# A change to a kernel

A Trainium2 kernel in Tile. Each change is traced through the code before it is run; then its result is given, and at the end why.

## The inputs

From the reference program:

~~~python
D_MODEL = 1024
BATCH = 1
SEQ = 256
DEPTH = 2
N_HEADS = 16
HEAD_DIM = D_MODEL // N_HEADS
N_KV_GROUPS = 4
HEADS_PER_GROUP = N_HEADS // N_KV_GROUPS
N_BRANCH = 3
CMP_LEN = 32
CMP_STRIDE = 16
CMP_HIDDEN = 4 * HEAD_DIM
SLC_LEN = 64
SLC_TOP_N = 16
WINDOW = 512
Q_BLOCK = 64
D_FF = 2816
CONV_WIDTH = 3
RMS_EPS = 1e-6
NEG_INF = -1e30
FORCE_SCORE = 1e30
kernel_name = "yoco_shortconv_nsa_macaron_trunk"
_drawn_inputs = setup_inputs
def setup_inputs(seed: int = 0) -> dict:
    key = jax.random.key(seed)
    ks = jax.random.split(key, 20)
    f32 = jnp.float32
    D = D_MODEL
    n_a = DEPTH // 2
    n_b = DEPTH - n_a
    kv_cols = N_BRANCH * 2 * N_KV_GROUPS * HEAD_DIM
    def dense(k, shape, fan_in):
        return jax.random.normal(k, shape, f32) * fan_in ** -0.5
    def small(k, shape, s):
        return jax.random.normal(k, shape, f32) * s
    return {
        "x": jax.random.normal(ks[0], (BATCH, SEQ, D), f32),
        "c": jax.random.normal(ks[1], (BATCH, D), f32),
        "ada_w": dense(ks[2], (DEPTH, D, 9 * D), D),
        "ada_b": small(ks[3], (DEPTH, 9 * D), 0.01),
        "norm_g": 1.0 + small(ks[4], (DEPTH, 3, 2, D), 0.05),
        "ffn_w_in": dense(ks[5], (DEPTH, 2, D, 2 * D_FF), D),
        "ffn_w_out": dense(ks[6], (DEPTH, 2, D_FF, D), D_FF),
        "a_w_in": dense(ks[7], (n_a, D, 3 * D), D),
        "a_conv": dense(ks[8], (n_a, CONV_WIDTH, D), CONV_WIDTH),
        "a_w_out": dense(ks[9], (n_a, D, D), D),
        "kv_norm_g": 1.0 + small(ks[10], (D,), 0.05),
        "kv_ada_w": dense(ks[11], (D, 2 * D), D),
        "kv_ada_b": small(ks[12], (2 * D,), 0.01),
        "kv_w": dense(ks[13], (D, kv_cols), D),
        "cmp_pos": small(ks[14], (2, CMP_LEN, HEAD_DIM), 0.1),
        "cmp_w1": dense(ks[15], (2, CMP_LEN * HEAD_DIM, CMP_HIDDEN), CMP_LEN * HEAD_DIM),
        "cmp_w2": dense(ks[16], (2, CMP_HIDDEN, HEAD_DIM), CMP_HIDDEN),
        "b_w_in": dense(ks[17], (n_b, D, N_HEADS * HEAD_DIM + N_BRANCH * N_HEADS), D),
        "b_w_out": dense(ks[18], (n_b, N_HEADS * HEAD_DIM, D), N_HEADS * HEAD_DIM),
    }
def setup_inputs(seed=0):
    import zlib
    import numpy as np
    out = dict(_drawn_inputs(seed))
    spreads = {}
    factors = {'ada_b': 2.838, 'kv_norm_g': 3.079, 'kv_ada_b': 8.0, 'cmp_pos': 9.158}
    for name, (base, spread) in spreads.items():
        noise = np.random.default_rng([zlib.crc32(name.encode()), seed]).standard_normal(out[name].shape)
        drawn = base * np.exp(spread * noise) if base else spread * noise
        out[name] = jnp.asarray(drawn.astype(out[name].dtype))
    for name, factor in factors.items():
        out[name] = (out[name] * factor).astype(out[name].dtype)
    return out
~~~

## The kernel

This version passes the check below.

~~~python
from contextlib import ExitStack
import numpy as np
import concourse.bass as bass
import concourse.tile as tile
from concourse import mybir
from concourse._compat import with_exitstack
F32 = mybir.dt.float32
F32R = mybir.dt.float32r
AF = mybir.ActivationFunctionType
OP = mybir.AluOpType
AX = mybir.AxisListType
D = 1024
S = 256
KC = 8
FC = 22
NH = 16
EPS = 1e-6
ADA = [(1, 0, 2), (4, 3, 5), (7, 6, 8), (10, 9, None), (19, 18, 11), (13, 12, 14), (16, 15, 17)]
class Trunk:
    RAW = 3
    UNITS = 6
    GEM = 3
    RATE_IN = (1.8, 1.5, 1.5, 1.5)
    RATE_OUT = (0.81, 0.75, 0.57, 0.75)
    RATE_0 = 0.7
    RATE_HEAD = 0.85
    RATE_CONV = 0.6
    RATE_OP = 0.0
    RATE_Q = 1.5
    def __init__(self, ctx, tc, aps, last_stage=6):
        self.tc, self.nc, self.a, self.last_stage = tc, tc.nc, aps, last_stage
        self.const = ctx.enter_context(tc.tile_pool(name="const", bufs=1))
        self.wp = ctx.enter_context(tc.tile_pool(name="wp", bufs=1))
        self.tmp = ctx.enter_context(tc.tile_pool(name="tmp", bufs=2))
        self.ps = ctx.enter_context(tc.tile_pool(name="ps", bufs=1, space=bass.MemoryType.PSUM))
        self.gem = ExitStack()
        self.gp = self.gem.enter_context(tc.tile_pool(name="gp", bufs=1))
        self.big = ctx.enter_context(ExitStack())
        ctx.enter_context(tc.manual_schedule())
    def w_init(self):
        a = self.a
        b = []
        for l in range(2):
            for s in range(2):
                if s == 1 and l == 0:
                    for p in range(4):
                        b += [(a["cu"][2 * p], 2), (a["cu"][2 * p + 1], 2), (a["bb"][p], 2)]
                    b += [(a["ao"][i], 2) for i in range(4)]
                if s == 1 and l == 1:
                    b += [(a["kvw"][i], 2) for i in range(6)]
                    b += [(a["bq"][i], 2) for i in range(4)]
                    b += [(a["bg"], 1)]
                    b += [(a["bo"][i], 2) for i in range(4)]
                b += [(a["wi"][l, s, f], 2) for f in range(0 if l or s else 3, FC)]
                b += [(a["wo"][l, s, d], 2) for d in range(11)]
        self.blocks = b
        self.units = [(i, u) for i, (_, n) in enumerate(b) for u in range(n)]
        self.raw, self.spl = {}, {}
        self.n_dma = self.n_spl = self.n_use = 0
    def w_dma(self, upto):
        while self.n_dma < min(upto, len(self.blocks)):
            src, n = self.blocks[self.n_dma]
            t = self.wp.tile([128, 2048], F32, name="raw", bufs=self.RAW)
            self.nc.sync.dma_start(t[:, :1024 if n == 1 else 2048], src)
            self.raw[self.n_dma] = t
            self.n_dma += 1
    def w_split(self, upto):
        nc = self.nc
        while self.n_spl < min(upto, len(self.units)):
            i, u = self.units[self.n_spl]
            self.w_dma(i + 1)
            raw = self.raw[i]
            hi = self.wp.tile([128, 1024], F32R, name="whi", bufs=self.UNITS)
            lo = self.wp.tile([128, 1024], F32R, name="wlo", bufs=self.UNITS)
            r = raw[:, u * 1024:u * 1024 + 1024]
            nc.scalar.activation(hi, r, AF.Copy)
            nc.vector.tensor_sub(lo, r, hi.bitcast(F32))
            self.spl[self.n_spl] = (hi, lo)
            self.n_spl += 1
            if u == self.blocks[i][1] - 1:
                self.raw.pop(i)
                self.w_dma(i + 1 + self.RAW)
    def w_take(self):
        i = self.n_use
        self.w_split(i + 1)
        self.n_use += 1
        return self.spl.pop(i)
    def w_ahead(self, more=0):
        self.w_split(self.n_use + self.UNITS - 1 + more)
    def g_init(self):
        o = []
        for sub in range(7):
            sc, sh, gt = ADA[sub]
            o += [((sc, k), (sh, k)) for k in range(KC)]
            if gt is not None:
                o += [((gt, k), (gt, k + 1)) for k in range(0, KC, 2)]
        self.g_order = o
        self.g_raw = {}
        self.n_gd = self.n_g = 0
        self.credit = 0.0
        self.g_hold = False
        self.g_count = dict.fromkeys(range(20), 0)
        self.g_done = set()
    def g_dma(self, upto):
        while self.n_gd < min(upto, len(self.g_order)):
            t = self.gp.tile([128, 2, D], F32, name="graw", bufs=self.GEM)
            self.nc.sync.dma_start(t, self.a["ada"][self.n_gd])
            self.g_raw[self.n_gd] = t
            self.n_gd += 1
    def g_step(self, n=1):
        nc = self.nc
        for _ in range(n):
            if self.n_g >= 2 * len(self.g_order):
                return
            q, h = divmod(self.n_g, 2)
            self.g_dma(q + 1)
            m, k = self.g_order[q][h]
            w = self.g_raw[q][:, h, :]
            nc.vector.scalar_tensor_tensor(w, w, 1.0, self.sc, op0=OP.mult, op1=OP.mult,
                                           accum_out=self.mod[:, m, k:k + 1])
            self.n_g += 1
            if h == 1:
                self.g_raw.pop(q)
                if not self.g_hold:
                    self.g_dma(q + 1 + self.GEM)
            self.g_count[m] += 1
            if self.g_count[m] == KC and m > 1:
                self.g_fin(m, 0, KC)
    def g_fin(self, m, k0, k1):
        nc = self.nc
        v = self.mod[:, m, k0:k1]
        nc.vector.tensor_add(v, v, self.modb[:, m, k0:k1])
        if m >= 18:
            if m == 19:
                nc.vector.scalar_tensor_tensor(v, v, 1.0, self.kvg[:, k0:k1], op0=OP.add, op1=OP.mult)
        else:
            l, r = divmod(m, 9)
            s, p = divmod(r, 3)
            if p == 1:
                nc.vector.scalar_tensor_tensor(v, v, 1.0, self.ng[:, l, s, 0, k0:k1], op0=OP.add, op1=OP.mult)
            elif p == 2:
                nc.vector.scalar_tensor_tensor(v, v, 1.0 if s == 1 else 0.5, self.ng[:, l, s, 1, k0:k1],
                                               op0=OP.mult, op1=OP.mult)
        self.g_done.add(m)
    def g_need(self, m):
        while m not in self.g_done:
            self.g_step()
    def pump(self, rate, more=-1):
        self.w_ahead(more)
        self.gem_pump(rate)
    def gem_pump(self, rate):
        self.credit += rate
        while self.credit >= 1:
            self.g_step()
            self.credit -= 1
    def mm3(self, out, wh, wl, xh, xl, start, stop):
        mm = self.nc.tensor.matmul
        mm(out, wh, xh, start=start, stop=False, skip_group_check=True)
        mm(out, wh, xl, start=False, stop=False, skip_group_check=True)
        mm(out, wl, xh, start=False, stop=stop, skip_group_check=True)
    def proj(self, hh, hl, n=1, nc_=2, each=None, out=None):
        out = out or [self.ps.tile([128, 2, S], F32, name="gu", bufs=4) for _ in range(n)]
        per = 4 if nc_ == 2 else 8
        i0 = self.n_use
        self.w_split(i0 + n * KC // per)
        self.n_use += n * KC // per
        for k0 in range(0, KC, per):
            un = [self.spl.pop(i0 + b * (KC // per) + k0 // per) for b in range(n)]
            for k in range(k0, k0 + per):
                for b in range(n):
                    for c in range(nc_):
                        at = ((k - k0) * nc_ + c) * 128
                        sl = slice(at, at + 128)
                        self.mm3(out[b][:, c, :], un[b][0][:, sl], un[b][1][:, sl], hh[:, k, :], hl[:, k, :],
                                 k == 0 and c == 0, k == KC - 1)
            if each:
                each()
        return out
    def tiny(self, name):
        return self.tmp.tile([128, 2], F32, name=name)
    def inverse(self, s, name, late=False):
        nc = self.nc
        q, v, iv, y, p, r = (self.tiny(n + name) for n in ("q", "v", "iv", "y", "p", "r"))
        nc.vector.tensor_scalar(v, s, 1.0 / D, EPS, op0=OP.mult, op1=OP.add)
        if late:
            nc.scalar.activation(q, v, AF.Sqrt)
        else:
            nc.scalar.activation(q, s, AF.Sqrt, bias=self.eps, scale=1.0 / D)
        nc.vector.reciprocal(iv, v)
        nc.vector.reciprocal(y, q)
        nc.vector.scalar_tensor_tensor(p, q, 0.5, iv, op0=OP.mult, op1=OP.mult)
        nc.vector.scalar_tensor_tensor(r, y, 0.5, p, op0=OP.mult, op1=OP.add)
        return r, iv
    def spread(self, r, tag):
        o = self.ps.tile([128, S], F32, name=tag, bufs=4 if tag == "gu" else 2)
        for h in range(2):
            self.nc.tensor.transpose(o[:, h * 128:h * 128 + 128], r[:, h:h + 1].to_broadcast([128, 128]), self.ident)
        return o
    def colsum(self, o, v, start, stop):
        for h in range(2):
            self.nc.tensor.matmul(o[:, h:h + 1], v[:, h * 128:h * 128 + 128], self.ones[:, 0:1],
                                  start=start and h == 0, stop=stop and h == 1, skip_group_check=True)
    def sum_x(self):
        nc = self.nc
        acc = self.tmp.tile([128, S], F32, name="sx", bufs=1)
        for k in range(KC):
            if k == 0:
                nc.scalar.activation(acc, self.x[:, k, :], AF.Square)
            else:
                q = self.tmp.tile([128, S], F32, name="e", bufs=12)
                nc.scalar.activation(q, self.x[:, k, :], AF.Square)
                nc.vector.tensor_add(acc, acc, q)
        self.sx_acc = acc
    def sum_x_fin(self):
        o = self.ps.tile([128, 2], F32, name="st", bufs=2)
        self.colsum(o, self.sx_acc, True, True)
        self.nc.vector.tensor_copy(self.sx, o)
    def make_t(self, k, ma, R):
        t = self.tmp.tile([128, S], F32, name="e", bufs=12)
        self.nc.vector.scalar_tensor_tensor(t, self.x[:, k, :], self.mod[:, ma, k:k + 1], R, op0=OP.mult, op1=OP.mult)
        return t
    def make_hi(self, k, mb, t, hh):
        self.nc.scalar.activation(hh[:, k, :], t, AF.Identity, bias=self.mod[:, mb, k:k + 1])
    def make_lo(self, k, mb, t, hh, hl):
        self.nc.vector.scalar_tensor_tensor(hl[:, k, :], t, self.mod[:, mb, k:k + 1], hh[:, k, :].bitcast(F32),
                                            op0=OP.add, op1=OP.subtract)
    def post_init(self, mg):
        self.mg = mg
        self.acc = {}
    def post_chunk(self, d, y):
        nc = self.nc
        st = {}
        for n in ("yy", "zz", "xz"):
            if d == 0:
                self.acc[n] = st[n] = self.tmp.tile([128, S], F32, name="a_" + n, bufs=1)
            else:
                st[n] = self.tmp.tile([128, S], F32, name="e", bufs=12)
        z = self.z[:, d, :]
        nc.scalar.activation(st["yy"], y, AF.Square)
        nc.scalar.activation(z, y, AF.Copy, scale=self.mod[:, self.mg, d:d + 1])
        nc.scalar.activation(st["zz"], y, AF.Square, scale=self.mod[:, self.mg, d:d + 1])
        nc.vector.tensor_mul(st["xz"], z, self.x[:, d, :])
        if 0 < d < KC - 1:
            for n in ("yy", "zz", "xz"):
                nc.vector.tensor_add(self.acc[n], self.acc[n], st[n])
        self.lastst = st
    def post_mid(self):
        yy = self.ps.tile([128, 2], F32, name="st", bufs=2)
        o = self.ps.tile([128, 4], F32, name="st", bufs=2)
        self.cs = {"yy": yy, "zz": o[:, 0:2], "xz": o[:, 2:4]}
        self.colsum(yy, self.acc["yy"], True, False)
    def post_finish(self, nxt, keep=False):
        nc = self.nc
        mm = nc.tensor.matmul
        cs = self.cs
        if nxt:
            self.colsum(cs["zz"], self.acc["zz"], True, False)
            self.wave = [self.ps.tile([128, 2, S], F32, name="gu", bufs=4) for _ in range(nxt[4])]
        self.colsum(cs["yy"], self.lastst["yy"], False, True)
        x, z = self.x, self.z
        if nxt:
            self.colsum(cs["xz"], self.acc["xz"], False, False)
            self.colsum(cs["zz"], self.lastst["zz"], False, False)
            self.colsum(cs["xz"], self.lastst["xz"], False, True)
        r, iv = self.inverse(cs["yy"], "1", True)
        R = self.spread(r, "gu")
        rz = {}
        def do_rz(k):
            if k < KC:
                rz[k] = self.tmp.tile([128, S], F32, name="e", bufs=12)
                nc.vector.tensor_mul(rz[k], z[:, k, :], R)
        def do_x(k):
            if k < KC:
                nc.vector.tensor_add(x[:, k, :], x[:, k, :], rz.pop(k))
        if not nxt:
            do_rz(0)
            for k in range(KC):
                do_rz(k + 1)
                do_x(k)
                nc.sync.dma_start(self.a["out"][:, k, :], x[:, k, :])
            return
        ma, mb, hh, hl = nxt[:4]
        a1, w, a2, a3 = (self.tiny(n) for n in ("a1", "wx", "a2", "a3"))
        nc.vector.tensor_mul(a1, iv, cs["zz"])
        nc.vector.scalar_tensor_tensor(a2, r, 2.0, cs["xz"], op0=OP.mult, op1=OP.mult)
        nc.vector.tensor_add(w, a1, self.sx)
        nc.vector.tensor_add(a3, a2, w)
        r2, _ = self.inverse(a3, "2")
        R2 = self.spread(r2, "y")
        do_rz(0)
        do_x(0)
        for k in range(KC):
            t = self.make_t(k, ma, R2)
            if k:
                self.make_hi(k, mb, t, hh)
                do_x(k + 1)
                do_rz(k + 2)
                self.make_lo(k, mb, t, hh, hl)
            else:
                nc.vector.tensor_scalar(hh[:, 0, :], t, self.mod[:, mb, 0:1], None, op0=OP.add)
                do_rz(1)
                self.make_lo(k, mb, t, hh, hl)
                do_x(1)
                do_rz(2)
            if k == 3 and nxt[4] == 3:
                self.w_ahead(1)
        if keep:
            self.R2 = self.tmp.tile([128, S], F32, name="R2", bufs=1)
            nc.scalar.activation(self.R2, R2, AF.Copy)
    def silu_table(self):
        t = self.tmp.tile([128, 1], F32, name="tbl")
        self.nc.scalar.activation(t, self.eps, AF.Silu)
    def sqrt_table(self):
        t = self.tmp.tile([128, 1], F32, name="tbl")
        self.nc.scalar.activation(t, self.eps, AF.Sqrt)
    def ffn(self, ia, fresh_x, nxt, kv=False):
        nc = self.nc
        hh, hl = self.hh, self.hl
        n = (0, 6, 9, 15).index(ia)
        if ia in (0, 15):
            hp = self.swap("hp")
            self.Hh = hp.tile([128, FC, S], F32R, name="Hh")
            self.Hl = hp.tile([128, FC, S], F32R, name="Hl")
        H, L = self.Hh, self.Hl
        hf = {}
        def evac_a(f, b):
            sg = self.tmp.tile([128, S], F32, name="e", bufs=12)
            hf[f] = self.tmp.tile([128, S], F32, name="e", bufs=12)
            nc.scalar.activation(sg, b[:, 0, :], AF.Silu)
            nc.vector.tensor_mul(hf[f], b[:, 1, :], sg)
        def evac_b(f):
            t = hf.pop(f)
            nc.scalar.activation(H[:, f, :], t, AF.Copy)
            nc.vector.tensor_sub(L[:, f, :], t, H[:, f, :].bitcast(F32))
        wave = self.proj(hh, hl, 3, out=self.wave) if ia else self.wave
        self.w_split(self.n_use + 3)
        self.g_dma(self.n_g // 2 + self.GEM)
        self.silu_table()
        if fresh_x:
            self.sum_x()
        pend = list(enumerate(wave))
        for f in range(3, FC):
            b = self.proj(hh, hl)[0]
            for q in pend:
                evac_a(*q)
                if f == 3:
                    evac_b(q[0])
            rate = self.RATE_IN[n] if ia or f > 8 else self.RATE_0
            self.gem_pump(rate / 2)
            self.w_ahead(-1)
            self.gem_pump(rate / 2)
            if f > 3:
                evac_b(f - 1)
            if fresh_x and f == 4:
                self.sum_x_fin()
            pend = [(f, b)]
        self.g_need(ia + 2)
        self.post_init(ia + 2)
        prev = None
        i = 0
        for d in range(8):
            y = self.ps.tile([128, S], F32, name="y", bufs=2)
            for f in range(FC):
                if i % 8 == 0:
                    wh, wl = self.w_take()
                sl = slice(i % 8 * 128, i % 8 * 128 + 128)
                self.mm3(y, wh[:, sl], wl[:, sl], H[:, f, :], L[:, f, :], f == 0, f == FC - 1)
                i += 1
                if f == 2:
                    if d == 0:
                        evac_a(*pend[0])
                        evac_b(FC - 1)
                        self.sqrt_table()
                    if prev:
                        self.post_chunk(*prev)
                        prev = None
                if i % 8 == 0:
                    self.pump(self.RATE_OUT[n] if d < 7 else 0, 0)
                if d == 7 and f == 13:
                    self.post_mid()
                if kv and f in (8, 16) and d < 4:
                    self.g_need(18)
                    k = 2 * d + f // 16
                    t = self.make_t(k, 19, self.R2)
                    self.make_hi(k, 18, t, hh)
                    self.make_lo(k, 18, t, hh, hl)
            prev = (d, y)
            if d == 5 and nxt:
                self.g_need(nxt[0])
                self.g_need(nxt[1])
        if kv:
            self.att_init()
            nxt = nxt and (*nxt, self.mh, self.ml, 1)
        self.post_chunk(*prev)
        self.post_finish(nxt, ia == 6)
    def conv(self, ia, nxt):
        nc = self.nc
        hh, hl = self.hh, self.hl
        H, L = self.Hh, self.Hl
        V = {}
        def gate(dc, b):
            cs = self.tmp.tile([128, S], F32, name="e", bufs=12)
            v = self.tmp.tile([128, 2 + S], F32, name="v", bufs=1)
            nc.scalar.activation(cs, b[:, 0, :], AF.Copy)
            nc.vector.memset(v[:, :2], 0.0)
            nc.vector.tensor_mul(v[:, 2:], b[:, 1, :], cs)
            y1 = self.tmp.tile([128, S], F32, name=("a_yy", "a_zz", "a_xz")[dc % 3], bufs=1)
            nc.vector.tensor_scalar(y1, v[:, 2:], self.cw[:, 2, dc:dc + 1], None, op0=OP.mult)
            nc.vector.scalar_tensor_tensor(y1, v[:, 1:1 + S], self.cw[:, 1, dc:dc + 1], y1, op0=OP.mult, op1=OP.add)
            nc.vector.scalar_tensor_tensor(y1, v[:, :S], self.cw[:, 0, dc:dc + 1], y1, op0=OP.mult, op1=OP.add)
            V[dc] = y1
        def out(p, b):
            m = [self.tmp.tile([128, S], F32, name="e", bufs=12) for _ in range(2)]
            for c in range(2):
                nc.vector.tensor_mul(m[c], b[:, c, :], V.pop(2 * p + c))
            for c in range(2):
                nc.scalar.activation(H[:, 2 * p + c, :], m[c], AF.Copy)
            return lambda: [nc.vector.tensor_sub(L[:, 2 * p + c, :], m[c], H[:, 2 * p + c, :].bitcast(F32))
                            for c in range(2)]
        def evac(i, b):
            p, q = divmod(i, 3)
            return gate(2 * p + q, b) if q < 2 else out(p, b)
        wave = self.proj(hh, hl, 3, out=self.wave)
        self.w_split(self.n_use + 3)
        self.sum_x()
        pend = list(enumerate(wave))
        for i in range(3, 12):
            b = self.proj(hh, hl)[0]
            then = [evac(*q) for q in pend]
            if i < 11:
                self.gem_pump(self.RATE_CONV)
            self.w_ahead(-1)
            for f in then:
                if f:
                    f()
            if i == 5:
                self.sum_x_fin()
            pend = [(i, b)]
        out(3, b)()
        self.sqrt_table()
        self.g_need(ia + 2)
        self.out_proj(H, L, ia + 2, nxt)
    def out_proj(self, H, L, mg, nxt):
        self.post_init(mg)
        prev = None
        i = 0
        for d in range(KC):
            y = self.ps.tile([128, S], F32, name="y", bufs=2)
            wh, wl = self.w_take()
            if prev:
                self.post_chunk(*prev)
            for k in range(KC):
                sl = slice(k * 128, k * 128 + 128)
                self.mm3(y, wh[:, sl], wl[:, sl], H[:, k, :], L[:, k, :], k == 0, k == KC - 1)
            self.pump(self.RATE_OP if d < 7 else 0, 0)
            if d == 5:
                self.g_need(nxt[0])
                self.g_need(nxt[1])
            prev = (d, y)
        self.post_mid()
        self.post_chunk(*prev)
        self.post_finish(nxt)
    def swap(self, name):
        self.big.close()
        return self.big.enter_context(self.tc.tile_pool(name=name, bufs=1))
    def att_init(self):
        nc, a = self.nc, self.a
        ap = self.ap = self.swap("ap")
        self.mh = ap.tile([128, KC, S], F32R, name="mh")
        self.ml = ap.tile([128, KC, S], F32R, name="ml")
        self.cst = ap.tile([128, a["cst"].shape[1]], F32, name="cst")
        nc.sync.dma_start(self.cst, a["cst"])
        self.w2 = ap.tile([128, 2, 192], F32, name="w2")
        nc.sync.dma_start(self.w2, a["w2"])
        cs = self.cst
        self.dist = cs[:, 0:256]
        self.biasc = cs[:, 256:768]
        self.rmask = cs[:, 768:776]
        self.someok = cs[:, 776:778]
        self.zb = self.z.rearrange("p k t -> p (k t)")
        self.KT = ap.tile([128, 2, 2, S], F32, name="KT")
        self.VN = ap.tile([128, 2, 2, S], F32, name="VN")
    def kv_proj(self):
        nc = self.nc
        hh, hl = self.hh, self.hl
        self.T2 = T2 = self.ap.tile([128, 2, 4, S], F32, name="q")
        self.g_hold = True
        left = 2 * self.n_gd - self.n_g
        for e in range(2):
            b = self.proj(hh, hl, out=self.wave[:1] if e == 0 else None)[0]
            kc = self.z[:, 2 * e:2 * e + 2, :]
            nc.scalar.activation(kc, b, AF.Copy)
            v = T2[:, e].rearrange("p (a h) t -> p a h t", h=2)
            nc.sync.dma_start(v[0:64, :, 0, :], kc[0:64])
            nc.sync.dma_start(v[0:64, :, 1, :], kc[64:128])
            nc.sync.dma_start(v[64:128, :, 0, 0:S - 1], kc[0:64, :, 1:])
            nc.sync.dma_start(v[64:128, :, 1, 0:S - 1], kc[64:128, :, 1:])
            self.w_ahead(-1)
            self.g_step(left // 3)
        self.w1 = []
        for br in range(2):
            b = self.proj(hh, hl)[0]
            nc.scalar.activation(self.KT[:, br], b, AF.Copy)
            self.w_ahead(-1)
            if br == 0:
                self.g_step(left - left // 3 * 2)
                self.w1_dma(3)
                self.sum_x()
        self.bT = [self.blocks_of(0), self.blocks_of(1)]
        for br in range(2):
            un = [self.w_take(), self.w_take()]
            for t in range(2):
                o = self.ps.tile([128, S], F32, name="y", bufs=2)
                ts = slice(t * 128, t * 128 + 128)
                for k in range(KC):
                    wh, wl = un[k // 4]
                    ws = slice(k % 4 * 256, k % 4 * 256 + 256)
                    mm = nc.tensor.matmul
                    mm(o, hh[:, k, ts], wh[:, ws], start=k == 0, stop=False)
                    mm(o, hl[:, k, ts], wh[:, ws], start=False, stop=False)
                    mm(o, hh[:, k, ts], wl[:, ws], start=False, stop=k == KC - 1)
                nc.scalar.activation(self.VN[:, t, br, :], o, AF.Copy)
            self.w_ahead(-1)
            if br == 0:
                self.sum_x_fin()
    def w1_dma(self, n):
        for i in range(len(self.w1), n):
            t = self.gp.tile([128, 2048], F32, name="graw", bufs=self.GEM)
            self.nc.sync.dma_start(t, self.a["w1"][i])
            self.w1.append(t)
    def blocks_of(self, e):
        at = 1024 * (1 - e)
        bT = self.zb[:, at:at + 960].rearrange("p (j g n) -> p j g n", j=16, g=4)
        for g in range(4):
            src = self.T2[:, e, g, :]
            ov = bass.AP(tensor=src.tensor, offset=src.offset, ap=[list(src.ap[0]), [2, 16], [16, 15]])
            self.nc.vector.tensor_add(bT[:, :, g, :], ov, self.pos[:, e, :, None].to_broadcast([128, 16, 15]))
        return bT
    def compress_a(self):
        nc = self.nc
        self.hid = []
        for e in range(2):
            bT = self.bT[e]
            o = self.ps.tile([128, S], F32, name="y", bufs=2)
            for i in range(2):
                w = self.w1[2 * e + i]
                for j in range(8):
                    jj = i * 8 + j
                    nc.tensor.matmul(o[:60], bT[:, jj].rearrange("p g n -> p (g n)"), w[:, j * 256:j * 256 + 256],
                                     start=jj == 0, stop=jj == 15)
                self.w1_dma(4)
            hd = self.tmp.tile([128, S], F32, name="e", bufs=12)
            nc.scalar.activation(hd[:60], o[:60], AF.Gelu_apprx_tanh)
            self.hid.append(hd)
        self.g_hold = False
        self.g_dma(self.n_g // 2 + self.GEM)
    def compress_b(self, q):
        nc = self.nc
        mm = nc.tensor.matmul
        hT = []
        for e in range(2):
            o = self.ps.tile([128, 2, 60], F32, name="st", bufs=2)
            for i in range(2):
                nc.tensor.transpose(o[:, i, :], self.hid[e][:60, i * 128:i * 128 + 128], self.ident[:60, :60])
            t = self.tmp.tile([128, 2, 60], F32, name="e", bufs=12)
            nc.vector.tensor_copy(t, o)
            hT.append(t)
        q(1)
        kp = self.ps.tile([128, 60], F32, name="st", bufs=2)
        for i in range(2):
            mm(kp, self.w2[:, i, 0:128], hT[0][:, i, :], start=i == 0, stop=i == 1)
        self.KC = self.ap.tile([128, 2, 32], F32, name="KC")
        nc.vector.memset(self.KC, 0.0)
        for h in range(2):
            p = slice(64 * h, 64 * h + 64)
            nc.vector.tensor_copy(self.KC[p, :, 16 * h:16 * h + 15],
                                  kp[p].rearrange("p (a h n) -> p a h n", a=2, h=2)[:, :, h, :])
        self.BD = self.ap.tile([128, 8, 128], F32, name="BD")
        rp = []
        vp = self.ps.tile([128, 2, 64], F32, name="st", bufs=2)
        for a in range(2):
            rep = self.tmp.tile([128, 2, 4, 32], F32, name="e", bufs=12)
            nc.vector.memset(rep, 0.0)
            for i in range(2):
                for h in range(2):
                    src = hT[1][:, i, (2 * a + h) * 15:(2 * a + h) * 15 + 15]
                    nc.vector.tensor_copy(rep[:, i, :, 16 * h:16 * h + 15], src[:, None, :].to_broadcast([128, 4, 15]))
            rp.append(rep)
        q(2)
        for a in range(2):
            for i in range(2):
                mm(vp[:, a, :], rp[a][:, i].rearrange("p c n -> p (c n)"), self.w2[:, i, 128:192],
                   start=a == 0 and i == 0, stop=a == 1 and i == 1, skip_group_check=True)
        for a in range(2):
            nc.vector.tensor_mul(self.BD[:, 4 * a:4 * a + 4].rearrange("p c (h d) -> p (c h) d", h=2),
                                 vp[:, a, None, :].to_broadcast([128, 8, 64]),
                                 self.rmask[:, :, None].to_broadcast([128, 8, 64]))
    def cmp_scores(self):
        nc = self.nc
        o = self.ps.tile([128, 2, 8, 32], F32, name="gu", bufs=4)
        for t in range(2):
            for c in range(8):
                nc.tensor.matmul(o[:, t, c, :], self.Q[:, c, t * 128:t * 128 + 128], self.KC[:, c // 4, :],
                                 start=t == 0 and c == 0, stop=t == 1 and c == 7, skip_group_check=True)
        self.co = o
    def cmp_soft(self):
        nc = self.nc
        o = self.co
        sf = self.zb[:, 1536:2048]
        s = sf.rearrange("p (a b) -> p a b", a=32)
        nc.vector.tensor_sub(sf, self.biasc, o.rearrange("p t c n -> p (t c n)"))
        m = self.tmp.tile([128, 32], F32, name="cm")
        l = self.tmp.tile([128, 32], F32, name="cl")
        nc.vector.tensor_reduce(m, s, axis=AX.X, op=OP.max)
        nc.vector.tensor_sub(s, s, m[:, :, None].to_broadcast([128, 32, 16]))
        nc.scalar.activation(sf, sf, AF.Exp)
        nc.vector.tensor_reduce(l, s, axis=AX.X, op=OP.add)
        nc.vector.tensor_scalar(l, l, 1e-30, None, op0=OP.max)
        nc.vector.reciprocal(m, l)
        nc.vector.tensor_mul(l.rearrange("p (t c) -> p t c", t=2), m.rearrange("p (t c) -> p t c", t=2), self.G[:, :, 0, :])
        for t in range(2):
            nc.vector.tensor_scalar(l[:, 16 * t:16 * t + 16], l[:, 16 * t:16 * t + 16], self.someok[:, t:t + 1], None, op0=OP.mult)
        nc.vector.tensor_mul(s, s, l[:, :, None].to_broadcast([128, 32, 16]))
        self.cp = sf
    def cmp_trans(self):
        nc = self.nc
        sf = self.cp
        pt = self.ps.tile([128, 2, S], F32, name="st", bufs=2)
        for t in range(2):
            for a in range(2):
                nc.tensor.transpose(pt[:, a, t * 128:t * 128 + 128], sf[:, (t * 2 + a) * 128:(t * 2 + a) * 128 + 128],
                                    self.ident)
        self.PcT = self.ap.tile([128, 2, S], F32, name="PcT")
        nc.scalar.activation(self.PcT, pt, AF.Copy)
    def q_proj(self, i):
        nc = self.nc
        if i == 0:
            self.Q = self.ap.tile([128, KC, S], F32, name="q")
        b = self.proj(self.mh, self.ml)[0]
        nc.scalar.activation(self.Q[:, 2 * i:2 * i + 2, :], b, AF.Copy, scale=-0.125)
        self.w_ahead(-1)
        self.gem_pump(self.RATE_Q)
    def gates(self):
        nc = self.nc
        b = self.proj(self.mh, self.ml, 1, 1)[0]
        g = self.tmp.tile([128, S], F32, name="e", bufs=12)
        nc.scalar.activation(g[:48], b[:48, 0, :], AF.Copy)
        o = self.ps.tile([128, 2, 48], F32, name="st", bufs=2)
        for t in range(2):
            nc.tensor.transpose(o[:, t, :], g[:48, t * 128:t * 128 + 128], self.ident[:48, :48])
        self.G = self.ap.tile([128, 2, 3, 16], F32, name="G")
        gv = self.G.rearrange("p t b h -> p t (b h)")
        nc.scalar.activation(gv, o, AF.Exp, scale=-1.0)
        nc.vector.tensor_scalar(gv, gv, 1.0, None, op0=OP.add)
        nc.vector.reciprocal(gv, gv)
    def heads(self):
        nc = self.nc
        mm = nc.tensor.matmul
        zb = self.zb
        st = {}
        def scores(i):
            c, h = divmod(i, 2)
            p = slice(64 * h, 64 * h + 64)
            s1 = self.ps.tile([128, 2, S], F32, name="gu", bufs=4)
            s0 = self.ps.tile([128, 2, 128], F32, name="gu", bufs=4)
            for br in range(2):
                mm(s1[:, br, :], self.Q[p, c, 128:256], self.KT[p, br, c // 4, :], start=br == 0, stop=br == 1,
                   skip_group_check=True)
            for br in range(2):
                mm(s0[:, br, :], self.Q[p, c, 0:128], self.KT[p, br, c // 4, 0:128], start=br == 0, stop=br == 1,
                   skip_group_check=True)
            st[i] = (s0, s1)
        def p_of(i):
            if i % 3 < 2:
                p = zb[:, i % 3 * 768:i % 3 * 768 + 768]
                return p[:, 512:].rearrange("p (b k) -> p b k", b=2), p[:, :512].rearrange("p (b k) -> p b k", b=2)
            p0 = self.tmp.tile([128, 2, 128], F32, name="p0", bufs=1)
            return p0, zb[:, 1536:].rearrange("p (b k) -> p b k", b=2)
        def bias(i):
            c, h = divmod(i, 2)
            head = (2 * (c // 4) + h) * 4 + c % 4
            st["b", i] = self.tmp.tile([128, S], F32, name="e", bufs=12)
            nc.scalar.activation(st["b", i], self.dist, AF.Copy, scale=2.0 ** (-8.0 * (head + 1) / NH))
        def soft_a(i):
            s0, s1 = st.pop(i)
            bs = st.pop(("b", i))
            mn = self.tmp.tile([128, 2, 2], F32, name="mn", bufs=4)
            l = self.tmp.tile([128, 2, 2], F32, name="ml", bufs=4)
            p0, p1 = p_of(i)
            for t, (s, p, b) in enumerate(((s0, p0, bs[:, 128:]), (s1, p1, bs))):
                for br in range(2):
                    nc.vector.tensor_tensor_reduce(p[:, br, :], s[:, br, :], b, 1.0, 3e38, OP.add, OP.min, mn[:, t, br:br + 1])
                    nc.scalar.activation(p[:, br, :], p[:, br, :], AF.Exp, bias=mn[:, t, br:br + 1], scale=-1.0,
                                         accum_out=l[:, t, br:br + 1])
            st[i] = (p0, p1, l)
        def soft_b(i):
            p0, p1, l = st[i]
            w = self.tmp.tile([128, 2, 2], F32, name="mw", bufs=4)
            nc.vector.reciprocal(w, l)
            nc.vector.tensor_mul(w, w, self.G[:, :, 1:3, i])
            for t, p in enumerate((p0, p1)):
                for br in range(2):
                    nc.vector.tensor_scalar(p[:, br, :], p[:, br, :], w[:, t, br:br + 1], None, op0=OP.mult)
        def trans(i):
            p0, p1, _ = st.pop(i)
            T = self.ap.tile([128, 2, 384], F32, name="pt", bufs=2)
            for br in range(2):
                o = self.ps.tile([128, 384], F32, name="st", bufs=2)
                nc.tensor.transpose(o[:, 0:128], p0[:, br, :], self.ident)
                nc.tensor.transpose(o[:, 128:256], p1[:, br, 0:128], self.ident)
                nc.tensor.transpose(o[:, 256:384], p1[:, br, 128:256], self.ident)
                if br == 0:
                    nc.scalar.activation(T[:, br, :], o, AF.Copy)
            st[i] = T
            return lambda: nc.vector.tensor_copy(T[:, 1, :], o)
        def pv(i):
            c, h = divmod(i, 2)
            T = st.pop(i)
            if h == 0:
                st["o"] = self.ps.tile([128, S], F32, name="y", bufs=2)
                mm(st["o"], self.BD[:, c, :], self.PcT[:, c // 4, :], start=True, stop=False, skip_group_check=True)
            o = st["o"][64 * h:64 * h + 64]
            g = 2 * (c // 4) + h
            for br in range(2):
                mm(o, self.VN[:, 0, br, g * 64:g * 64 + 64], T[:, br, 0:256], start=False, stop=False, skip_group_check=True)
                mm(o[:, 128:256], self.VN[:, 1, br, g * 64:g * 64 + 64], T[:, br, 256:384], start=False, stop=br == 1,
                   skip_group_check=True)
            return (c, st["o"]) if h else None
        def evac(c, o):
            nc.scalar.activation(self.hh[:, c, :], o, AF.Copy)
            nc.vector.tensor_sub(self.hl[:, c, :], o, self.hh[:, c, :].bitcast(F32))
        for i in range(3):
            bias(i)
        self.cmp_scores()
        scores(0)
        self.cmp_soft()
        soft_a(0)
        scores(1)
        soft_a(1)
        soft_b(0)
        scores(2)
        self.cmp_trans()
        done = None
        for i in range(NH):
            late = trans(i)
            if i + 1 < NH:
                soft_b(i + 1)
            if i + 2 < NH:
                soft_a(i + 2)
            late()
            if i + 3 < NH:
                bias(i + 3)
            if done:
                evac(*done)
            done = pv(i - 1) if i else None
            if i + 3 < NH:
                scores(i + 3)
            self.gem_pump(self.RATE_HEAD)
        if done:
            evac(*done)
        evac(*pv(NH - 1))
    def nsa(self, nxt):
        self.kv_proj()
        self.compress_a()
        self.q_proj(0)
        self.compress_b(self.q_proj)
        self.q_proj(3)
        self.gates()
        self.heads()
        self.sqrt_table()
        self.g_need(14)
        self.out_proj(self.hh, self.hl, 14, nxt)
    def run(self):
        nc, a = self.nc, self.a
        c = self.const
        self.w_init()
        self.g_init()
        self.x = c.tile([128, KC, S], F32, name="x")
        self.z = c.tile([128, KC, S], F32, name="z")
        self.hh = c.tile([128, KC, S], F32R, name="hh")
        self.hl = c.tile([128, KC, S], F32R, name="hl")
        self.sc = self.gp.tile([128, D], F32, name="sc")
        self.sx = c.tile([128, 2], F32, name="sxt")
        self.mod = c.tile([128, 20, 8], F32, name="mod")
        self.ones = c.tile([128, 128], F32, name="ones")
        self.eps = c.tile([128, 1], F32, name="eps")
        sm = c.tile([128, a["sm"].shape[1]], F32, name="sm")
        self.ident = sm[:, 320:448]
        cc = a["c"]
        nc.sync.dma_start(self.sc, bass.AP(tensor=cc.tensor, offset=cc.offset, ap=[[0, 128], [1, D]]))
        nc.sync.dma_start(self.x, a["x"])
        nc.sync.dma_start(sm, a["sm"])
        first = []
        def first_dma():
            t = self.wp.tile([128, 2048], F32, name="raw", bufs=self.RAW)
            nc.sync.dma_start(t[:, :1536], a["wf"][len(first)])
            first.append(t)
        self.g_dma(1)
        first_dma()
        self.g_dma(3)
        first_dma()
        self.modb = sm[:, 0:160].rearrange("p (m k) -> p m k", m=20)
        self.ng = sm[:, 160:256].rearrange("p (l s e k) -> p l s e k", l=2, s=3, e=2)
        self.kvg = sm[:, 256:264]
        self.cw = sm[:, 264:288].rearrange("p (t k) -> p t k", t=3)
        self.pos = sm[:, 288:320].rearrange("p (e j) -> p e j", e=2)
        nc.vector.memset(self.ones, 1.0)
        nc.vector.memset(self.eps, EPS)
        nc.scalar.activation(self.sc, self.sc, AF.Silu)
        one = c.tile([128, KC], F32, name="one")
        nc.vector.tensor_scalar(one, self.modb[:, 1, :], 1.0, None, op0=OP.add)
        self.sqrt_table()
        acc = [self.tmp.tile([128, S], F32, name="e", bufs=12) for _ in range(2)]
        for k in range(KC):
            q = acc[k] if k < 2 else self.tmp.tile([128, S], F32, name="e", bufs=12)
            nc.scalar.activation(q, self.x[:, k, :], AF.Square)
            if k > 1:
                nc.vector.tensor_add(acc[k % 2], acc[k % 2], q)
        o = self.ps.tile([128, 2], F32, name="st", bufs=2)
        for i in range(2):
            self.colsum(o, acc[i], i == 0, i == 1)
        self.g_step(1)
        nc.vector.tensor_copy(self.sx, o)
        self.g_step(1)
        R = self.spread(self.inverse(self.sx, "2")[0], "y")
        self.wave = [self.ps.tile([128, 2, S], F32, name="gu", bufs=4) for _ in range(3)]
        hs = {}
        def lo(k):
            nc.vector.tensor_sub(self.hl[:, k, :], hs.pop(k), self.hh[:, k, :].bitcast(F32))
        for k in range(KC):
            self.g_hold = k > 4
            if k:
                self.g_step(2)
            if k in (1, 4):
                first_dma()
            v = self.mod[:, 1, k:k + 1]
            nc.vector.scalar_tensor_tensor(v, v, one[:, k:k + 1], self.ng[:, 0, 0, 0, k:k + 1], op0=OP.add, op1=OP.mult)
            t = self.make_t(k, 1, R)
            v = self.mod[:, 0, k:k + 1]
            nc.vector.tensor_add(v, v, self.modb[:, 0, k:k + 1])
            h = hs[k] = self.tmp.tile([128, S], F32, name="e", bufs=12)
            nc.scalar.activation(h, t, AF.Identity, bias=v)
            nc.scalar.activation(self.hh[:, k, :], h, AF.Copy)
            for b in range(3):
                for c in range(2):
                    at = (k % 2 * 3 + b) * 256 + c * 128
                    nc.tensor.matmul(self.wave[b][:, c, :], first[k // 2][:, at:at + 128], h,
                                     start=k == 0 and c == 0, stop=k == KC - 1, skip_group_check=True)
            if k:
                lo(k - 1)
            if k == 4:
                self.w_dma(1)
            if k == 6:
                self.w_dma(2)
                self.g_dma(self.n_g // 2 + 1)
        lo(KC - 1)
        self.w_dma(3)
        self.g_hold = False
        self.g_done |= {0, 1}
        h = (self.hh, self.hl)
        n = self.last_stage
        self.ffn(0, False, (4, 3, *h, 3) if n > 1 else None)
        if n == 1: return
        self.conv(3, (7, 6, *h, 3) if n > 2 else None)
        if n == 2: return
        self.ffn(6, True, (10, 9, *h, 3) if n > 3 else None)
        if n == 3: return
        self.ffn(9, True, (13, 12) if n > 4 else None, kv=True)
        if n == 4: return
        self.nsa((16, 15, *h, 3) if n > 5 else None)
        if n == 5: return
        self.ffn(15, True, None)
@with_exitstack
def trunk_kernel(ctx, tc, aps, last_stage=6):
    t = Trunk(ctx, tc, aps, last_stage)
    t.run()
    t.big.close()
    t.gem.close()
def lay(inp):
    f = {n: np.asarray(v) for n, v in inp.items()}
    r = {}
    ca = np.ascontiguousarray
    r["x"] = ca(f["x"][0].T.reshape(KC, 128, S).transpose(1, 0, 2))
    r["c"] = ca(f["c"])
    ada = np.concatenate([f["ada_w"].transpose(0, 2, 1).reshape(18, D, D), f["kv_ada_w"].T.reshape(2, D, D)])
    ada = ada.reshape(20, KC, 128, D)
    blocks = []
    for sc, sh, gt in ADA:
        blocks.append(np.stack([ada[sc], ada[sh]], 2))
        if gt is not None:
            blocks.append(ada[gt].reshape(4, 2, 128, D).transpose(0, 2, 1, 3))
    r["ada"] = ca(np.concatenate(blocks))
    modb = np.concatenate([f["ada_b"].reshape(18, 8, 128), f["kv_ada_b"].reshape(2, 8, 128)])
    cols = [modb.reshape(160, 128), f["norm_g"].reshape(96, 128), f["kv_norm_g"].reshape(8, 128),
            f["a_conv"].reshape(24, 128), f["cmp_pos"].reshape(32, 128)]
    r["sm"] = ca(np.concatenate([*cols, np.eye(128, dtype=np.float32)]).T)
    def cols128(w):
        v = w.reshape(KC, 128, 4, 2, 128)
        return ca(v.transpose(2, 1, 3, 0, 4)).reshape(4, 128, 2048)
    def cols256(w, pairs):
        v = w.reshape(KC, 128, -1).transpose(1, 0, 2)
        return ca(np.stack([np.concatenate([v[:, :, o:o + 128] for o in p], -1) for p in pairs])).reshape(len(pairs), 128, 2048)
    F = FC * 128
    r["wi"] = np.stack([np.stack([cols256(f["ffn_w_in"][l, s], [(i * 128, F + i * 128) for i in range(FC)])
                                  for s in range(2)]) for l in range(2)])
    v = r["wi"][0, 0, :3].reshape(3, 128, 4, 2, 256)
    r["wf"] = ca(v.transpose(2, 1, 3, 0, 4)).reshape(4, 128, 1536)
    wo = f["ffn_w_out"].reshape(2, 2, FC, 128, 8, 128).transpose(0, 1, 4, 2, 3, 5).reshape(2, 2, 11, 16, 128, 128)
    r["wo"] = ca(wo.transpose(0, 1, 2, 4, 3, 5)).reshape(2, 2, 11, 128, 2048)
    aw = f["a_w_in"][0]
    r["cu"] = cols256(aw, [(D + i * 128, 2 * D + i * 128) for i in range(8)])
    r["bb"] = cols256(aw, [(i * 256, i * 256 + 128) for i in range(4)])
    r["ao"] = cols128(f["a_w_out"][0])
    kv = f["kv_w"]
    r["kvw"] = cols256(kv, [(o * 256, o * 256 + 128) for o in (0, 1, 2, 4, 3, 5)])
    r["w1"] = ca(f["cmp_w1"].reshape(2, 2, 8, 128, 256).transpose(0, 1, 3, 2, 4)).reshape(4, 128, 2048)
    w2 = f["cmp_w2"].reshape(2, 2, 128, 64)
    r["w2"] = ca(np.concatenate([w2[0], w2[0], w2[1]], -1).transpose(1, 0, 2))
    heads = [(2 * (c // 4) + h) * 4 + c % 4 for c in range(8) for h in range(2)]
    order = np.concatenate([np.arange(64) + 64 * h for h in heads])
    bw = f["b_w_in"][0]
    r["bq"] = cols256(bw[:, order], [(i * 256, i * 256 + 128) for i in range(4)])
    gates = np.zeros((D, 128), np.float32)
    gates[:, :48] = bw[:, [D + b * NH + h for b in range(3) for h in heads]]
    r["bg"] = ca(gates.reshape(KC, 128, 128).transpose(1, 0, 2)).reshape(128, 1024)
    r["bo"] = cols128(f["b_w_out"][0][order])
    r["cst"] = consts(heads)
    return r
def consts(heads):
    big = 1e32
    q = np.arange(128)[:, None]
    j = np.arange(256)[None, :]
    dist = np.where(j - 128 <= q, q + 128 - j, big).astype(np.float64)
    slope = 2.0 ** (-8.0 * (np.array(heads) + 1) / NH)
    t = np.arange(2)[None, :, None] * 128 + q[:, :, None]
    n = np.arange(16)[None, None, :]
    dc = t - (16 * n + 31)
    ok = (dc >= 0) & (n < 15)
    bc = np.where(ok[:, :, None, :], -slope[None, None, :, None] * dc[:, :, None, :], -1e30)
    row = np.arange(128)[:, None]
    ch = np.arange(8)[None, :]
    rm = row // 16 == ch
    parts = [dist, bc.reshape(128, 512), rm, ok.any(-1)]
    return np.ascontiguousarray(np.concatenate([p.astype(np.float32) for p in parts], 1))
def kernel(**inputs):
    import concourse.bacc as bacc
    from concourse.bass_utils import run_bass_kernel_spmd
    arrays = {f"in_{n}_dram": v for n, v in lay(inputs).items()}
    nc = bacc.Bacc("TRN2", target_bir_lowering=False, num_devices=1)
    aps = {n[3:-5]: nc.dram_tensor(n, v.shape, mybir.dt.from_np(v.dtype), kind="ExternalInput").ap()
           for n, v in arrays.items()}
    aps["out"] = nc.dram_tensor("out_0_dram", (128, KC, S), F32, kind="ExternalOutput").ap()
    with tile.TileContext(nc) as tc:
        trunk_kernel(tc, aps)
    r = run_bass_kernel_spmd(nc, [arrays], core_ids=[0])
    got = r.results[0]["out_0_dram"]
    return np.ascontiguousarray(got.transpose(2, 1, 0)).reshape(1, S, D)
~~~

## The check

Each version is built for the chip and then run in the instruction-level simulator with its race detector on. The run must end, and the outputs must be finite and agree with the reference within bounds. A version can fail by a data race, a semaphore race, a deadlock, NaN or inf, wrong values, a read of memory that it has not written, or a refusal by the build. The simulator fills memory that was never written with NaN and refuses most reads of bytes that still belong to an earlier tile. Tile gives a tile its slot at its first write; tiles of one tag take their slots in the order in which the code first writes them, while other ready work may be reordered; a deadlock over slots is found when the kernel is built.

## Change 1, to the kernel above

~~~diff
--- before.py
+++ after.py
@@ -250,6 +250,9 @@
         self.cs = {"yy": yy, "zz": o[:, 0:2], "xz": o[:, 2:4]}
         self.colsum(yy, self.acc["yy"], True, False)
     def post_finish(self, nxt, keep=False):
+        for _ in self.post_steps(nxt, keep):
+            pass
+    def post_steps(self, nxt, keep=False):
         nc = self.nc
         mm = nc.tensor.matmul
         cs = self.cs
@@ -263,7 +266,12 @@
             self.colsum(cs["zz"], self.lastst["zz"], False, False)
             self.colsum(cs["xz"], self.lastst["xz"], False, True)
         r, iv = self.inverse(cs["yy"], "1", True)
+        apart = nxt and not nxt[4]
+        if apart:
+            yield
         R = self.spread(r, "gu")
+        if apart:
+            R = self.keep(R, "R1")
         rz = {}
         def do_rz(k):
             if k < KC:
@@ -286,7 +294,14 @@
         nc.vector.tensor_add(w, a1, self.sx)
         nc.vector.tensor_add(a3, a2, w)
         r2, _ = self.inverse(a3, "2")
+        if apart:
+            yield
         R2 = self.spread(r2, "y")
+        if apart:
+            R2 = self.keep(R2, "R2")
+            yield
+            self.g_need(ma)
+            self.g_need(mb)
         do_rz(0)
         do_x(0)
         for k in range(KC):
@@ -304,9 +319,14 @@
                 do_rz(2)
             if k == 3 and nxt[4] == 3:
                 self.w_ahead(1)
+            if apart:
+                yield
         if keep:
-            self.R2 = self.tmp.tile([128, S], F32, name="R2", bufs=1)
-            nc.scalar.activation(self.R2, R2, AF.Copy)
+            self.R2 = self.keep(R2, "R2")
+    def keep(self, v, name):
+        t = self.tmp.tile([128, S], F32, name=name, bufs=1)
+        self.nc.scalar.activation(t, v, AF.Copy)
+        return t
     def silu_table(self):
         t = self.tmp.tile([128, 1], F32, name="tbl")
         self.nc.scalar.activation(t, self.eps, AF.Silu)
@@ -385,14 +405,15 @@
                     self.make_hi(k, 18, t, hh)
                     self.make_lo(k, 18, t, hh, hl)
             prev = (d, y)
-            if d == 5 and nxt:
+            if d == 5 and nxt and not kv:
                 self.g_need(nxt[0])
                 self.g_need(nxt[1])
+        self.post_chunk(*prev)
         if kv:
             self.att_init()
-            nxt = nxt and (*nxt, self.mh, self.ml, 1)
-        self.post_chunk(*prev)
-        self.post_finish(nxt, ia == 6)
+            self.steps = self.post_steps((*nxt, self.mh, self.ml, 0))
+        else:
+            self.post_finish(nxt, ia == 6)
     def conv(self, ia, nxt):
         nc = self.nc
         hh, hl = self.hh, self.hl
@@ -483,12 +504,15 @@
     def kv_proj(self):
         nc = self.nc
         hh, hl = self.hh, self.hl
+        step = lambda n=1: [next(self.steps, None) for _ in range(n)]
         self.T2 = T2 = self.ap.tile([128, 2, 4, S], F32, name="q")
+        self.BD = self.ap.tile([128, 8, 128], F32, name="BD")
         self.g_hold = True
         left = 2 * self.n_gd - self.n_g
         for e in range(2):
-            b = self.proj(hh, hl, out=self.wave[:1] if e == 0 else None)[0]
-            kc = self.z[:, 2 * e:2 * e + 2, :]
+            b = self.proj(hh, hl)[0]
+            step()
+            kc = self.BD[:, 4 * e:4 * e + 4].rearrange("p (a b) n -> p a (b n)", a=2)
             nc.scalar.activation(kc, b, AF.Copy)
             v = T2[:, e].rearrange("p (a h) t -> p a h t", h=2)
             nc.sync.dma_start(v[0:64, :, 0, :], kc[0:64])
@@ -500,13 +524,14 @@
         self.w1 = []
         for br in range(2):
             b = self.proj(hh, hl)[0]
+            if br == 0:
+                step()
             nc.scalar.activation(self.KT[:, br], b, AF.Copy)
             self.w_ahead(-1)
             if br == 0:
                 self.g_step(left - left // 3 * 2)
                 self.w1_dma(3)
-                self.sum_x()
-        self.bT = [self.blocks_of(0), self.blocks_of(1)]
+            step(2)
         for br in range(2):
             un = [self.w_take(), self.w_take()]
             for t in range(2):
@@ -521,8 +546,7 @@
                     mm(o, hh[:, k, ts], wl[:, ws], start=False, stop=k == KC - 1)
                 nc.scalar.activation(self.VN[:, t, br, :], o, AF.Copy)
             self.w_ahead(-1)
-            if br == 0:
-                self.sum_x_fin()
+            step(2)
     def w1_dma(self, n):
         for i in range(len(self.w1), n):
             t = self.gp.tile([128, 2048], F32, name="graw", bufs=self.GEM)
@@ -575,7 +599,6 @@
             p = slice(64 * h, 64 * h + 64)
             nc.vector.tensor_copy(self.KC[p, :, 16 * h:16 * h + 15],
                                   kp[p].rearrange("p (a h n) -> p a h n", a=2, h=2)[:, :, h, :])
-        self.BD = self.ap.tile([128, 8, 128], F32, name="BD")
         rp = []
         vp = self.ps.tile([128, 2, 64], F32, name="st", bufs=2)
         for a in range(2):
@@ -761,8 +784,11 @@
         evac(*pv(NH - 1))
     def nsa(self, nxt):
         self.kv_proj()
+        self.q_proj(0)
+        self.bT = [self.blocks_of(0), self.blocks_of(1)]
+        self.sum_x()
         self.compress_a()
-        self.q_proj(0)
+        self.sum_x_fin()
         self.compress_b(self.q_proj)
         self.q_proj(3)
         self.gates()
~~~

### Trace

1. The diff, hunk by hunk.
- `post_finish` drains a new generator, `post_steps`.
- `apart` (`nxt[4] == 0`) adds yields and copies R into a new tmp tag "R1" and R2 into "R2"; both `g_need` calls move into this generator.
- `keep` replaces the inline R2 copy.
- `ffn`: for kv, the `g_need` at d == 5 goes, `post_chunk` precedes `att_init`, and the generator is stored unstarted.
- `kv_proj`: BD (pool ap) is made early and stages `kc` in place of z; both projections take fresh "gu" tiles; `step` calls are added; `sum_x`, `blocks_of` and `sum_x_fin` go.
- `compress_b`: the BD allocation goes.
- `nsa`: `q_proj(0)` moves ahead of `blocks_of`, `sum_x` and `compress_a`; `sum_x_fin` follows `compress_a`.

2. Are all yields consumed? The generator yields after the first inverse, after the second inverse and after the R2 copy, then once for each of 8 k: 11. Calls: e=0 one, e=1 one, K br=0 one plus two, K br=1 two, VN two and two: 1+1+1+2+2+2+2 = 11. The eleventh `next` runs k=7 whole and stops at its yield; after it only `if keep:` remains, and keep is False. mh and ml are therefore complete before `q_proj(0)`. `self.wave` becomes an empty list, and the first projection no longer reads it. Closed.

3. z: does anything overwrite it before the last `do_rz`? `do_rz(k + 2)` reads z[:, 7] at k=5, in VN br=0. `kc` no longer lies in z, and `blocks_of`, which writes zb, now follows all the steps. z is safe; moving `blocks_of` later is what makes it so.

4. BD as staging: `self.BD[:, 4 * e:4 * e + 4]` is [128,4,128], rearranged to [128,2,256], matching the projection tile. It is fp32 SBUF, written by ScalarE from PSUM and read by the four DMAs. `compress_b` later multiplies into both halves and writes all 8 chunks; the tracked WAR edges to the DMAs order that. Closed.

5. The "st" tag: `post_mid` makes yy and o. Does anything ask for "st" before step two finishes reading `cs["zz"]` and `cs["xz"]`? The next requests are `sum_x_fin` and `compress_b`, both after all steps. The lastst tiles ("e", 12 slots) are read in step one, with no "e" allocation between. Closed. R takes a "gu" slot and is copied to R1 at once; R2 takes "y" and is copied too, so neither is held in PSUM.

6. "R2" has bufs=1. The old R2 is last read by `make_t(k, 19, self.R2)` at d < 4 in the same ffn, before step three writes the new one. R1 adds 256 x 4 = 1 KiB per partition; growth is small.

7. `g_need(13)` and `g_need(12)` now run after `w1_dma(3)` has taken all three "graw" slots, with readers only in `compress_a`. Could they request another? Pairs for 13 and 12 end at index 12+12+12+8+12+8 = 64, so at n_g = 128. Steps: 16 at the start; ffn 0 about 4.2+23.4+15.4, giving 59; conv 4.8, giving about 64; ffn 6 28.5+14.2, about 106; ffn 9 28.5+10.8, about 146. 146 exceeds 128, so both modulations are in `g_done` and nothing is requested. This suspicion ends harmlessly.

8. The reordering in `nsa`. `kv_proj` makes `T2 = self.ap.tile([128, 2, 4, S], F32, name="q")`. `q_proj(0)` makes `self.Q = self.ap.tile([128, KC, S], F32, name="q")`. Both carry the tag "q" in pool ap, opened by `swap` with `bufs=1`: one slot of 8 KiB. Who reads T2 last? `src = self.T2[:, e, g, :]` in `blocks_of`, eight VectorE adds. Before the change those were written inside `kv_proj`, before `q_proj(0)`. Now they come after it.

9. What does Q's first write need? It is `nc.scalar.activation(self.Q[:, 2 * i:2 * i + 2, :], b, AF.Copy, scale=-0.125)` with i=0. Its slot comes free when T2 is released, and the release depends on every accessor of T2, including the eight later adds. So an ACT instruction waits for VectorE instructions written after it.

10. Could the adds simply run first, being on another engine? They do not read Q. Look at what lies between them on VectorE. After the copy, `q_proj(0)` calls `self.w_ahead(-1)`. After VN br=1 the splits stand at n_use + 4. The projection takes 2 units, so `w_ahead(-1)` must split 2 more. Each split is `nc.scalar.activation(hi, r, AF.Copy)` then `nc.vector.tensor_sub(lo, r, hi.bitcast(F32))`. The hi copy sits behind the Q copy on ACT; the lo subtraction needs hi and sits ahead of `blocks_of` on VectorE. The Trainium skill's PSUM page states that the ScalarE and VectorE queues are strict FIFO.

11. The ring in written order: Q copy (ACT) waits for T2's release; the release waits for the `blocks_of` adds (VectorE); the adds are behind the lo subtraction; that waits for hi, which is behind the Q copy on ACT. The code opens `tc.manual_schedule()`, which points to the written order being kept. A scheduler that hoists the adds above the blocked copy would break the ring. The printed lines do not show how far `manual_schedule` forbids that.

12. Remaining moves: `sum_x` now reads x after every `do_x`, and `sum_x_fin` takes "st" before `compress_b`. `compress_a` reads bT after `blocks_of`. These are in order.

13. Weighing: z, BD, the PSUM tags, R2 and the gemv slots all close. The single "q" slot does not: the second tile is first written before the first tile's last reader, with ACT and VectorE tied by the weight split between. Expected is a slot deadlock found at the build, before any value is computed. The residual doubt is reordering of ready work.

Verdict before the run: it deadlocks (chance of passing: 7 in 100).

### Result

The version deadlocked.

~~~text
DeadlockException: Deadlock detected!
Tile raw_9036 (needed by I-9037, InstDMACopy from kernel.py::64) is waiting for a slot of tag 'raw' (without tag= or offset=, a tile's tag is its name) of pool 'wp' (bufs=3); all of that tag's slots are held by raw_8814, raw_8890, raw_8966.
Tile q_8977 (needed by I-9027, InstActivation from kernel.py::663) is waiting for a slot of tag 'q' (without tag= or offset=, a tile's tag is its name) of pool 'ap' (bufs=1); all of that tag's slots are held by q_8484.
If the tiles on a line above must be live at the same time, raise bufs= for their tag or give some of them another tag.
  line 979, in kernel: with tile.TileContext(nc) as tc:
~~~

## Trying a fix

Steps 8 to 11 found it: q_8977 is Q, q_8484 is T2, and raw_9036 likely stalls behind. `blocks_of` must precede `q_proj(0)`. Same slip: that call's `gem_pump` requests "graw" before `compress_a` reads w1; it must wait while `g_hold` stands.

~~~diff
--- before.py
+++ after.py
@@ -663,5 +663,6 @@
         nc.scalar.activation(self.Q[:, 2 * i:2 * i + 2, :], b, AF.Copy, scale=-0.125)
         self.w_ahead(-1)
-        self.gem_pump(self.RATE_Q)
+        if not self.g_hold:
+            self.gem_pump(self.RATE_Q)
     def gates(self):
         nc = self.nc
@@ -785,6 +786,6 @@
     def nsa(self, nxt):
         self.kv_proj()
+        self.bT = [self.blocks_of(0), self.blocks_of(1)]
         self.q_proj(0)
-        self.bT = [self.blocks_of(0), self.blocks_of(1)]
         self.sum_x()
         self.compress_a()
~~~

T2's last adds now stand before Q's first copy, and after all eleven steps, so z stays safe. About 152 modulation steps are done by then, enough for 16 and 15; three later `q_proj` calls and the heads supply the other eight. `g_hold` falls in `compress_a`, so only the first call skips its pump. The remaining risk is another hidden slot wait or SBUF space for R1; both look small. Chance of passing: 87 in 100.

The patched version passed the check.

The run confirms that the two edits together cure the fault for the check; the patched version was not run on a chip. The guard was not tested alone. "it must wait" is too strong: with `blocks_of` written first, `compress_a` can free a "graw" slot without that pump. So the guard defers more than needed, giving up two modulation steps beside the first `q_proj`. The rest of change 1 stays.

## Why change 1 failed

A tile's slot passes on only after all its accessors, so with one slot the last reader of the old tile must not stand behind an instruction that waits for the first write of the new one. Before the change `blocks_of` stood inside `kv_proj`, ahead of `q_proj(0)`, and that order protected the slot.

On a chip. The build stops while the instructions are being ordered, so no program exists and nothing reaches a chip.

The trace in hindsight. The verdict was right, and steps 8 to 11 decided it. One closing is false: step 13 counts the gemv slots as closed. Step 7 checked only the two `g_need` calls, but `q_proj(0)` also runs `self.gem_pump(self.RATE_Q)`. With about 152 of the 160 modulation steps done, `g_step` there asks for a further "graw" tile while three `w1` tiles hold the slots until `compress_a`. In the failing version that step stands ahead of `blocks_of` on VectorE, and `compress_a` needs `bT`, so by the code a second ring was written there; the message does not show it. Writing `blocks_of` first opens that ring too, and the guard takes the request away altogether.

Recounted: 11 yields against 11 calls; 64 pairs, hence 128 steps, for modulations 12 and 13, against about 146 done; a "q" slot of 8192 bytes; two units split after the Q copy, inside `q_proj(0)`.

Step 11 left open whether `manual_schedule` lets ready adds pass the blocked copy, since its code is not printed. The result settles that they did not get past in this build. The trace did not foresee the second waiting tag, "raw". By the code that wait follows from the first ring: the "raw" slot is freed only by a split in `q_proj(0)`, whose hi copy stands behind the Q copy on ACT.

To carry over. When a change leaves the last reader of a tile written after the first write of the tile that takes over its slot (with `bufs=1`, the next tile of the tag), check on each engine whether that reader stands behind an instruction that waits, directly or through other engines, for that first write. Where the written order is kept, any such tie closes a ring; here it was the weight split between ACT and VectorE.
